# A change to a kernel

A Trainium2 kernel in raw Bass. Each change is traced through the code before it is run; then its result is given, and at the end why.

## The inputs

From the reference program:

~~~python
D_MODEL = 1024
BATCH = 1
SEQ = 512
DEPTH = 2
DEC_BATCH = 8
DEC_SEQ = 16
PAST_LEN = 256
CHUNK = 64
N_EVEN = (DEPTH + 1) // 2
N_ODD = DEPTH // 2
RMS_EPS = 1e-6
LN_EPS = 1e-5
CONF_DIM = 512
CONF_WIDTH = 31
SSD_HEADS = 8
SSD_HEAD_DIM = 64
SSD_DIM = SSD_HEADS * SSD_HEAD_DIM
SSD_STATE = 128
SSD_GROUPS = 2
SSD_CONV = 4
SSD_XBC = SSD_DIM + 2 * SSD_GROUPS * SSD_STATE
SSD_CHUNK = CHUNK
EV_PROJ = 2 * CONF_DIM + SSD_DIM + SSD_XBC + SSD_HEADS
EV_MIX = CONF_DIM + SSD_DIM
SC_DIM = 512
SC_WIDTH = 3
FOX_HEADS = 8
FOX_HEAD_DIM = 64
FOX_DIM = FOX_HEADS * FOX_HEAD_DIM
Q_BLOCK = 128
OD_PROJ = 3 * SC_DIM + 3 * FOX_DIM + FOX_HEADS
OD_MIX = SC_DIM + FOX_DIM
MEM_TOKENS = 256
MEM_HEADS = 4
MEM_HEAD_DIM = 128
MEM_DIM = MEM_HEADS * MEM_HEAD_DIM
FFN_DIM = -(-8 * D_MODEL // (3 * 256)) * 256
kernel_name = 'hybrid_stream_encoder_step'
~~~

The reference program's inputs, by name, type and shape:

~~~text
x_prompt: float32 [1, 512, 1024]
x_sample: float32 [8, 16, 1024]
state_conf_conv: float32 [1, 8, 30, 512]
state_ssd_conv: float32 [1, 8, 3, 1024]
state_ssd: float32 [1, 8, 8, 64, 128]
state_sconv: float32 [1, 8, 2, 512]
cache_fox_k: float32 [1, 8, 256, 8, 64]
cache_fox_v: float32 [1, 8, 256, 8, 64]
cache_fox_logf: float32 [1, 8, 256, 8]
cache_mem_k: float32 [2, 8, 256, 4, 128]
cache_mem_v: float32 [2, 8, 256, 4, 128]
mem_prompt: float32 [1, 256, 1024]
norm_mix_g: float32 [2, 1024]
norm_cross_g: float32 [2, 1024]
norm_mem_g: float32 [2, 1024]
norm_ffn_g: float32 [2, 1024]
ev_w_in: float32 [1, 1024, 2568]
ev_w_out: float32 [1, 1024, 1024]
conf_dw_w: float32 [1, 31, 512]
conf_dw_b: float32 [1, 512]
conf_ln_g: float32 [1, 512]
conf_ln_b: float32 [1, 512]
ssd_conv_w: float32 [1, 4, 1024]
ssd_conv_b: float32 [1, 1024]
ssd_dt_bias: float32 [1, 8]
ssd_a_log: float32 [1, 8]
ssd_d: float32 [1, 8]
ssd_norm_g: float32 [1, 512]
od_w_in: float32 [1, 1024, 3080]
od_w_out: float32 [1, 1024, 1024]
sconv_w: float32 [1, 3, 512]
fox_q_norm_g: float32 [1, 64]
fox_k_norm_g: float32 [1, 64]
fox_f_bias: float32 [1, 8]
xa_wq: float32 [2, 1024, 512]
xa_wk: float32 [2, 1024, 512]
xa_wv: float32 [2, 1024, 512]
xa_wo: float32 [2, 512, 1024]
xa_q_norm_g: float32 [2, 128]
xa_k_norm_g: float32 [2, 128]
ffn_w1: float32 [2, 1024, 2816]
ffn_w3: float32 [2, 1024, 2816]
ffn_w2: float32 [2, 2816, 1024]
~~~

## The kernel

This version passes the check below. Parts that the changes do not touch are left out, as marked.

~~~python
from contextlib import ExitStack
import numpy as np
import concourse.bass as bass
from concourse import mybir
F32 = mybir.dt.float32
F32R = mybir.dt.float32r
ALU = mybir.AluOpType
ACT = mybir.ActivationFunctionType
AX_X = mybir.AxisListType.X
P = 128
D = 1024
KD = D // P
SEQ, REQ, STEP = 512, 8, 16
NS = REQ * STEP
T = SEQ + NS
PAST = 256
HID = 2816
KH = HID // P
HALF = KH // 2
KS = 6
CONF, CW = 512, 31
XBC, XW = 1024, 4
SC, SW = 512, 3
NH = 8
HD = 64
MH, MT = 4, 256
CPROMPT, CREQ = CW - 1 + SEQ, CW - 1 + STEP
CONF_ROW = CPROMPT + REQ * CREQ
XPROMPT, XREQ = XW - 1 + SEQ, XW - 1 + STEP
XBC_ROW = XPROMPT + REQ * XREQ
SPROMPT, SREQ = SW - 1 + SEQ, SW - 1 + STEP
SC_ROW = SPROMPT + REQ * SREQ
NCH = T // P
NSEG = SEQ // P + REQ
KALL = PAST + STEP
NEG = -1e30
RING = 4
WCH = 2048
# ... lines 39 to 43 left out
for _n, _w in (("ident", P), ("ones", P), ("half", P), ("cmask", P), ("lmask", P), ("smask", P),
               ("d8", NH), ("sel", 4 * P), ("nd16", P), ("req", REQ), ("negwin", 240), ("r16", P), ("m16", STEP)):
    _place(CONST, _n, _w)
PAR = {}
for _n, _w in (("mix0", KD), ("mix1", KD), ("cross0", KD), ("cross1", KD), ("mem0", KD), ("mem1", KD),
               ("ffn0", KD), ("ffn1", KD), ("cw", 4 * CW), ("cb", 4), ("lng", 4), ("lnb", 4),
               ("xw", KD * XW), ("xb", KD), ("gn", 4), ("sw", 4 * SW), ("fq", 1), ("fk", 1),
               ("xq0", 1), ("xq1", 1), ("xk0", 1), ("xk1", 1), ("dskip", 4),
               ("dtb", 1), ("alog", 1), ("fb", 1), ("wdt", KD * NH), ("wf", KD * NH)):
    _place(PAR, _n, _w)
SCAN_TILES = 5 * (NCH - 1) + 4 + REQ
TILE = {}
# ... lines 56 to 62 stand in the diff
TILE0 = {k: v[0] for k, v in TILE.items() if k != "_"}
APPLIED, NORM, _a, _m = {}, [], 0, 0
for _n, _c in ([("mix0", 8), ("mem", 16)] + [(f"mk{l}.{j}", 0) for l in range(2) for j in range(4)]
               + [("mean", 4), ("var", 4), ("gn0", 2), ("gn1", 2), ("cross0", 8)]
               + [(f"q0.{j}", 1) for j in range(4)] + [("ffn0", 8), ("mix1", 8)]
# ... lines 68 to 70 left out
    APPLIED[_n] = _a
# ... lines 72 to 79 left out
CHUNKS, CHUNK, PIECE0 = [], {}, {"_": 0}
def _chunks(name, count, width, ends):
    CHUNK[name] = len(CHUNKS)
    CHUNKS.extend(("w_" + name, i, width, ends(i)) for i in range(count))
def _pairs(tile):
    return lambda i: TILE0[tile] + 2 * i + 2
def _cross_ffn(l):
    _chunks("q" + l, 2, WCH, _pairs("q" + l))
    _chunks("wo" + l, 4, 4 * 256, _pairs("wo" + l))
    for half in "ab":
        for name in ("up" + l + half, "down" + l + half):
            PIECE0[name] = PIECE0["_"]
            count, width = (HALF, WCH) if name[0] == "u" else (KD, HALF * P)
            PIECE0["_"] += 2 * count
            _chunks(name, count, width, lambda i: -(PIECE0[name] + 2 * i + 2))
_chunks("glu", 4, WCH, _pairs("glu"))
for _l in "01":
    _chunks("mk" + _l, 2, WCH, _pairs("mk" + _l))
    _chunks("mv" + _l, 2, WCH, lambda i, t="mv" + _l: TILE0[t] + 2)
_chunks("xbc", 4, WCH, _pairs("xbc"))
# ... lines 100 to 109 stand in the diff
NFOX = 4 * NH + REQ
NX = 10
SCALE_X = 128 ** -0.5
def build(nc, dram):
    ctx = ExitStack()
    with ctx:
        def sb(name, shape):
            return ctx.enter_context(nc.sbuf_tensor(name, shape, F32))
        def sem(name):
            return ctx.enter_context(nc.semaphore(name))
        const = sb("const", [P, CONST["_"]])
        par = sb("par", [P, PAR["_"]])
        def cst(name, rows=P):
            o, n = CONST[name]
            return const[0:rows, o:o + n]
        def pr(name, i=0, rows=P):
            o = PAR[name][0] + i
            return par[0:rows, o:o + 1]
# ... lines 128 to 132 left out
        tmp = work[:, 2:4, :]
        mkT = sb("mkT", [P, LAYERS, MH, MT])
        mv = sb("mv", [P, LAYERS, 2, 512])
        small = sb("small", [P, 8])
        stats = sb("stats", [P, 2, 8])
        csend = sb("csend", [NH, NSEG])
        cdiag = sb("cdiag", [NH, NSEG, NH])
# ... lines 140 to 148 stand in the diff
        assert 2 * KD * T + 2 * HALF * T + 4 * KD * P <= KD * T + ARENA
        class Region:
            def __init__(self, at=0):
                self.at = at
            def __call__(self, *shape, rows=P):
                n = int(np.prod(shape))
                v = arena[0:rows, self.at:self.at + n]
                self.at += n
                assert self.at <= ARENA, self.at
                names = "abcd"[:len(shape)]
                if len(shape) > 1:
                    v = v.rearrange(f"p ({' '.join(names)}) -> p {' '.join(names)}",
                                    **{c: s for c, s in zip(names[1:], shape[1:])})
                return v
# ... lines 163 to 180 left out
        Lm = r(NH, P)
        ysc = r(4, P)
        assert r.at <= scan_room
        r = Region(scan_room + 4 * T)
        Pm = r(NH, P)
# ... lines 186 to 207 stand in the diff
        xkc = r(4, 2, MH, MT)
        xvc = r(4, 2, 2, 512)
        xqb = r(REQ, 320)
        wf = work[:, :, :].rearrange("p a b -> p (a b)")
        fP = wf[:, 0:3 * 512].rearrange("p (b m) -> p b m", b=3)
# ... lines 213 to 215 left out
        G = [ctx.enter_context(nc.psum_tensor(f"G{i}", [P, 1024], F32)) for i in range(2)]
        S = ctx.enter_context(nc.psum_tensor("S", [P, 2, 512], F32))
        Q = ctx.enter_context(nc.psum_tensor("Q", [P, 2, 512], F32))
        QF = Q[:, :, :].rearrange("p a b -> p (a b)")
        HT = T // 2
# ... lines 221 to 226 stand in the diff
        chunk_in = [sem(f"chunk_in{i}") for i in range(RING)]
        tile_done = sem("tile_done")
        read = [sem(f"read{i}") for i in range(2)]
        S_done, Q_done = sem("S_done"), sem("Q_done")
        S_read = [sem(f"S_read{i}") for i in range(2)]
        Q_read = [sem(f"Q_read{i}") for i in range(2)]
        act_self, dve_self = sem("act_self"), sem("dve_self")
        sq_ready, sq_used = sem("sq_ready"), sem("sq_used")
        added = sem("added")
        stat_read, rstd_ready = sem("stat_read"), sem("rstd_ready")
        applied = sem("applied")
        mk_applied, pool_self = sem("mk_applied"), sem("pool_self")
        small_ready, outs = sem("small_ready"), sem("outs")
        conv, xconv, xbc_done = sem("conv"), sem("xconv"), sem("xbc_done")
        mixed = sem("mixed")
        dt_abs, dt_log, cs_ready, de_ready = map(sem, ("dt_abs", "dt_log", "cs_ready", "de_ready"))
        state_in, xdte_ready, gated, hT_zero = map(sem, ("state_in", "xdte_ready", "gated", "hT_zero"))
        fdif_ready = sem("fdif_ready")
        neg_ready, prob_ready, qblk_ready = map(sem, ("neg_ready", "prob_ready", "qblk_ready"))
        keys_in = [sem(f"keys_in{i}") for i in range(2)]
        values_in = [sem(f"values_in{i}") for i in range(2)]
        xcache_in = [sem(f"xcache_in{i}") for i in range(4)]
        sc_in, flog_in, f_abs, f_log, f_ready, fcum_ready, gbc = map(
            sem, ("sc_in", "flog_in", "f_abs", "f_log", "f_ready", "fcum_ready", "gbc"))
        block = ctx.enter_context(nc.Block())
        CONV_OUTS = 8 + 16
        SCAN_OUTS = CONV_OUTS + 2 + 2
        ODD_OUTS = SCAN_OUTS + 8 + 3
        def tile_wait(eng, n):
            eng.wait_ge(tile_done, n + 1)
        def read_wait(eng, n):
            eng.wait_ge(read[n % 2], n // 2 + 1)
        def padded(buf, j, pad, prompt, req, off):
            a = buf[:, j, off:off + SEQ]
            b = buf[:, j, prompt:prompt + REQ * req].rearrange("p (r t) -> p r t", r=REQ)
            return a, b[:, :, off:off + STEP]
# ... lines 263 to 275 stand in the diff
        def _(sp):
            sp.dma_start(const[:, :], dram["const"]).then_inc(const_in, 16)
            for k in range(0, KD, 2):
                sp.dma_start(x[:, k:k + 2, :], dram["x"][:, k:k + 2, :]).then_inc(x_in[k // 2], 16)
            sp.dma_start(par[:, :], dram["par"]).then_inc(par_in, 16)
            def load(c, idx, free):
                array, _, width, _ = CHUNKS[c]
                if free is not None:
                    done, count = free
                    sp.wait_ge(done, count)
                sp.dma_start(ring[:, c % RING, 0:width], dram[array][idx].rearrange("a p n -> (a p) n"))\
                    .then_inc(chunk_in[c % RING], 16)
            def slot_free(c):
                if c < RING:
                    return None
                count = CHUNKS[c - RING][3]
                return (tile_done, count) if count > 0 else (split, -count)
# ... lines 293 to 299 stand in the diff
                    loops = count // RING
                    with sp.Fori(1, loops) as i:
                        for u in range(RING):
                            load(c + u, bass.ds(i * RING + u, 1),
                                 (split, i * (2 * RING) + (PIECE0[name] + 2 * (u + 1 - RING))))
# ... lines 305 to 311 left out
        def _(pool):
            stores = [0]
            def store(dst, src):
                pool.dma_start(dst, src).then_inc(outs, 16)
                stores[0] += 1
            def stores_landed():
                pool.wait_ge(outs, 16 * stores[0])
# ... lines 319 to 353 left out
            read_wait(pool, TILE0["scan"] + 5 * (NCH - 1) - 1)
# ... lines 355 to 358 left out
            stores_landed()
            assert stores[0] == SCAN_OUTS
            def cross_caches(l, after):
                tile_wait(pool, after)
                for n in range(4):
# ... lines 364 to 373 stand in the diff
                    pool.wait_ge(S_done, 2 * NCH + NX + 4 * NH + rq - 1)
                pool.dma_start(kc[:, rq % 2], dram["fox_k"][rq]).then_inc(keys_in[rq % 2], 16)
            def fox_values(rq):
                if rq >= 2:
                    tile_wait(pool, TILE0["fo"] + 4 * NH + rq - 2)
                pool.dma_start(vc[:, rq % 2], dram["fox_v"][rq]).then_inc(values_in[rq % 2], 16)
            for rq in range(2):
                fox_keys(rq)
                fox_values(rq)
            pool.wait_ge(sc_in, 16 * 4)
            for j in range(4):
                read_wait(pool, TILE0["cgu"] + 2 * j + 1)
                store(dram["o_sc_p"][:, j], cgu[:, j, SEQ:SEQ + SW - 1])
                store(dram["o_sc_s"][:, j], cgu[:, j, SPROMPT:].rearrange(
                    "p (r t) -> p r t", r=REQ)[:, :, STEP:])
            pool.wait_ge(applied, APPLIED["fqk.7"])
            store(dram["o_fk"], fqk[:, 4:8, :])
            for c in range(NCH):
                read_wait(pool, TILE0["fv"] + c)
            store(dram["o_fv"], fv)
            pool.wait_ge(f_ready, 1)
            store(dram["o_fl"], fl)
# ... lines 396 to 409 left out
        def _(pe):
# ... lines 411 to 417 left out
            def begin(n, before=None):
                pe.wait_ge(read[n % 2], n // 2 if before is None else before)
                return G[n % 2]
            def project(n, wslot, col, KT, rhs, cols=256, width=T, normed=None):
                out = begin(n)
                wide = min(512, width)
                for k in range(KT):
                    if normed is not None:
                        pe.wait_ge(applied, normed + k)
                    w = ring[:, wslot, k * cols + col:k * cols + col + P]
                    first, last = k == 0, k == KT - 1
                    m = mm(out[:, 0:wide], w, rhs(k)[:, 0:wide], first, last)
# ... lines 430 to 436 stand in the diff
                pe.wait_ge(split, p + 1)
                for k in range(KT):
# ... lines 439 to 445 stand in the diff
                                   k == 0 and start == 0 and wpart + xpart == 0,
                                   stop and k == KT - 1 and wpart == 1)
                m.then_inc(tile_done if stop else half_used, 1)
            def rows(buf):
                return lambda k: buf[:, k, :]
            def stat(k, tiles, ones, width=T, src=None):
                if k == 0:
                    pe.wait_ge(stat_read, nstat[0])
                    for b in range(2):
                        pe.wait_ge(Q_read[b], nQ[b])
                    nstat[0] += 1
                if src is None:
                    pe.wait_ge(sq_ready, nready[0] + 1)
                    src = sq[:, nready[0] % 2, :]
                    nready[0] += 1
                wide = min(512, width)
                m = mm(QF[:, 0:wide], ones, src[:, 0:wide], k == 0, k == tiles - 1)
                if width > 512:
                    m = mm(QF[:, 512:width], ones, src[:, 512:width], k == 0, k == tiles - 1)
                m.then_inc(sq_used, 1)
# ... lines 466 to 473 left out
            def projections(name, tiles, KT, rhs, cols=256, after=None, norm=None):
                normed = APPLIED[norm] - KD + 1 if norm else None
                for n in range(tiles):
                    if n % 2 == 0:
                        s = chunk(CHUNK[name] + n // 2)
                    project(TILE0[name] + n, s, n % 2 * P, KT, rhs, cols=cols, normed=None if n else normed)
                    if after:
                        after(n)
            def residual_stat(norms):
                pe.wait_ge(added, SUM_ADDS * (norms + 1))
# ... lines 484 to 494 stand in the diff
                m.then_inc(tile_done, 1)
            def frame_major(n, lhs, sa, sc):
                out = begin(n)
                for k in range(KD):
# ... lines 499 to 502 left out
                m.then_inc(tile_done, 1)
            for k in range(KD):
                stat(k, KD, ones)
            projections("glu", 8, KD, rows(h), norm="mix0",
                        after=lambda n: n == 1 and [stat(k, KD, ones, MT) for k in range(KD)])
# ... lines 508 to 527 left out
            for v in range(2):
                for c in range(NCH):
                    at = (v * NCH + c) * NH
                    m = nc.tensor.transpose(out[:, at:at + NH], dtb[:, 1 + v, c * P:(c + 1) * P],
                                            ident[0:NH, 0:NH])
            m.then_inc(tile_done, 1)
# ... lines 534 to 541 left out
            for c in range(NCH):
# ... lines 543 to 583 left out
                if run:
                    pe.wait_ge(state_in, 16)
                    for rq in range(REQ):
                        for j in range(4):
                            at = SEQ + rq * STEP
# ... lines 589 to 611 left out
            def cross_and_ffn(l):
# ... lines 613 to 643 left out
                def values(it):
# ... lines 645 to 647 left out
                    for sl in range(2):
# ... lines 649 to 655 left out
                        for e in range(2):
                            for hh in range(MH):
                                at = e * 64 + hh * STEP
# ... lines 659 to 662 left out
                    m.then_inc(tile_done, 1)
# ... lines 664 to 674 left out
                for half in "ab":
                    t0, p0 = TILE0[f"up{l}{half}"], PIECE0[f"up{l}{half}"]
# ... lines 677 to 682 left out
                    t0, p0 = TILE0[f"down{l}{half}"], PIECE0[f"down{l}{half}"]
                    read_wait(pe, t0 - 2 * HALF + 2 * KS - 1)
                    def down(j, i=0, before=None):
                        n, p = t0 + j, i * 4 + (p0 + 2 * j)
                        split_product(n, 0, p, KS, gs, before=before, stop=False)
                        read_wait(pe, t0 - 1)
                        split_product(n, 1, p + 1, HALF - KS, gs, start=KS)
                    with pe.Fori(0, KD // 2) as i:
                        for j in range(2):
                            down(j, i, before=i + (t0 + j) // 2)
                if l == 0:
                    residual_stat(2)
            pe.wait_ge(mixed, 4)
# ... lines 696 to 712 stand in the diff
            def fox_scores(it):
                b = it % 2
                fill_S(b)
                if it < 4 * NH:
# ... lines 717 to 725 left out
                else:
                    rq = it - 4 * NH
                    old, new = S[:, b, 0:PAST], S[:, b, PAST:PAST + P]
                    pe.wait_ge(qblk_ready, 1 + rq + 1)
                    pe.wait_ge(keys_in[rq % 2], 16 * (rq // 2 + 1))
# ... lines 731 to 752 left out
            def fox_values(it):
# ... lines 754 to 763 left out
                else:
                    rq = it - 4 * NH
                    pe.wait_ge(values_in[rq % 2], 16 * (rq // 2 + 1))
# ... lines 767 to 771 left out
                m.then_inc(tile_done, 1)
            for it in range(NFOX + 3):
                if it < NFOX:
                    fox_scores(it)
                if 2 <= it <= NFOX + 1:
                    fox_transposes(it - 2)
                if it >= 3:
# ... lines 779 to 785 stand in the diff
            nsq, nsum, nstat, nself = [0], [0], [0], [0]
            def A(*a, **k):
                return nc.scalar.activation(*a, **k)
            def own(ins):
                ins.then_inc(act_self, 1)
                nself[0] += 1
                act.wait_ge(act_self, nself[0])
            def square(src, width=T):
                if nsq[0] >= 2:
                    act.wait_ge(sq_used, SUMMED[nsq[0] - 2])
                A(sq[:, nsq[0] % 2, 0:width], src, ACT.Square).then_inc(sq_ready, 1)
                nsq[0] += 1
            def sums(tiles):
# ... lines 799 to 801 left out
                if m >= 2:
                    by_pool, count = NORM[m - 2]
                    act.wait_ge(mk_applied if by_pool else applied, count)
                nstat[0] += 1
                return rstd[:, m % 2, :]
            def inv_std(tiles, scale, eps=0, width=T):
                r = sums(tiles)[:, 0:width]
                A(r, QF[:, 0:width], ACT.Ln, scale=scale, bias=small[:, eps:eps + 1]).then_inc(stat_read, 1)
                act.wait_ge(stat_read, nstat[0])
                A(r, r, ACT.Exp, scale=-0.5).then_inc(rstd_ready, 1)
# ... lines 812 to 823 stand in the diff
                        inv_std(1, scale, width=width)
                inv_std(1, scale, width=width)
            def high_part(name, u, s, done, count, i=0):
                c = CHUNK[name] + u
                if s == 0:
                    act.wait_ge(chunk_in[c % RING], i * 16 + 16 * (c // RING + 1))
                act.wait_ge(done, count)
                src, hi, _ = piece(name, u, s)
                A(hi, src, ACT.Copy).then_inc(high, 1)
            def residual_square(norms, n, j):
# ... lines 834 to 836 left out
                else:
                    act.wait_ge(added, SUM_ADDS * norms + max(1, j - 2))
                    A(sq[:, nsq[0] % 2, :], x[:, j, :], ACT.Square).then_inc(sq_ready, 1)
# ... lines 840 to 851 left out
            t0 = TILE0["glu"]
            for j in range(4):
                if j >= 2:
                    read_wait(act, t0 + 2 * (j - 2) + 1)
# ... lines 856 to 922 left out
            def cross_and_ffn(l):
# ... lines 924 to 926 left out
                def exps(it):
# ... lines 928 to 930 left out
                    for sl in range(2):
                        m = A(xP[:, it % 3, sl, :], S[:, b, sl * MT:(sl + 1) * MT], ACT.Exp, scale=SCALE_X,
                              bias=stats[:, b, 2 + sl:3 + sl], accum_out=stats[:, b, 4 + sl:5 + sl])
                    m.then_inc(S_read[b], 1)
                def turned(it):
                    b, i = it % 2, first + it
                    act.wait_ge(Q_done, 2 * NCH + i + 1)
                    if it >= 2:
                        tile_wait(act, TILE0[f"xo{l}"] + it - 2)
# ... lines 940 to 948 left out
                for k in range(KD):
                    act.wait_ge(h_raw, KD * l + k + 1)
                    A(hs[:, 0, k, :], raw_tile(k), ACT.Copy).then_inc(h_hi, 1)
                def gate(j, n, step=0):
                    act.wait_ge(read[(n + 1) % 2], step * RING + (n - 3) // 2 + 1)
                    act.wait_ge(tile_done, step * (2 * RING) + n + 1)
                    A(tmp[:, j % 2, :], GF[n % 2], ACT.Silu).then_inc(read[n % 2], 1)
                for half in "ab":
                    up, down = f"up{l}{half}", f"down{l}{half}"
                    t0 = TILE0[up]
                    def tiles(u, i=0):
# ... lines 960 to 970 left out
                    for j in range(KD):
                        nxt = (down, j + 1) if j < KD - 1 else (f"up{l}b", 0)
                        if j < KD - 1 or half == "a":
                            high_part(*nxt, 0, half_used, KD * (2 * l + (half == "b")) + j + 1)
                            high_part(*nxt, 1, tile_done, TILE0[down] + j + 1)
                        if l == 0 and half == "b":
                            residual_square(2, TILE0[down] + j, j)
# ... lines 978 to 994 stand in the diff
                b, i, w = it % 2, NX + it, fox_width(it)
                act.wait_ge(neg_ready, i + 1)
                act.wait_ge(Q_done, 2 * NCH + i - 2)
                A(fP[:, it % 3, 0:w], S[:, b, 0:w], ACT.Exp, bias=stats[:, b, 2:3],
                  accum_out=stats[:, b, 4:5]).then_inc(S_read[b], 1)
            def fox_turned(it):
                b, i, w = it % 2, NX + it, fox_width(it)
                act.wait_ge(Q_done, 2 * NCH + i + 1)
                if it >= 2:
                    tile_wait(act, TILE0["fo"] + it - 2)
# ... lines 1005 to 1014 left out
        def _(dve):
            v = nc.vector
            nself, nnorm, nadd = [0], [0], [0]
            def own(ins):
                ins.then_inc(dve_self, 1)
                nself[0] += 1
                dve.wait_ge(dve_self, nself[0])
            def norm(pairs, gain, width=T):
                m = nnorm[0]
                dve.wait_ge(rstd_ready, m + 1)
                for j, (dst, src) in enumerate(pairs):
                    v.scalar_tensor_tensor(out=dst, in0=src, scalar=gain(j), in1=rstd[:, m % 2, 0:width],
                                           op0=ALU.mult, op1=ALU.mult).then_inc(applied, 1)
                nnorm[0] += 1
            def norm_x(name):
                norm([(h[:, k, :], x[:, k, :]) for k in range(KD)], lambda k: pr(name, k))
            def add_residual(name, after=None):
                for j in range(KD):
                    n = TILE0[name] + j
                    tile_wait(dve, n)
# ... lines 1035 to 1052 left out
            def low_part(name, u, s, i=0):
                dve.wait_ge(high, i * (2 * RING) + (PIECE0[name] + 2 * u + s + 1))
                src, hi, lo = piece(name, u, s)
                v.tensor_tensor(lo, src, hi.bitcast(F32), ALU.subtract).then_inc(split, 1)
# ... lines 1057 to 1084 left out
            dst = [d for j in range(4) for d in (acc[:, j, 0:SEQ], runs(acc[:, j, SEQ:T]))]
            for i, d in enumerate(dst):
                src = padded(aglu, i // 2, 0, CPROMPT, CREQ, 0)[i % 2]
                v.tensor_scalar(d, src, pr("cw", i // 2 * CW), pr("cb", i // 2), ALU.mult, ALU.add)\
                    .then_inc(conv, 1)
            with dve.Fori(1, CW) as w:
                for i, d in enumerate(dst):
                    j = i // 2
                    if i % 2 == 0:
                        src = aglu[:, j, bass.ds(w, SEQ)]
                    else:
                        src = aglu[:, j, CPROMPT:].rearrange("p (r t) -> p r t", r=REQ)[:, :, bass.ds(w, STEP)]
# ... lines 1097 to 1214 left out
            def cross_and_ffn(l):
# ... lines 1216 to 1221 left out
                for hh in range(MH):
                    ins = v.tensor_copy(xqb[:, :, hh * 80:hh * 80 + STEP], runs(xq[:, hh, SEQ:T]))
# ... lines 1224 to 1239 left out
                def results(it):
# ... lines 1241 to 1243 left out
                    if it < 8:
                        qt, hh = it // 2, 2 * (it % 2)
                        ins = v.tensor_copy(xo[:, hh:hh + 2, qt * P:(qt + 1) * P],
                                            o[:, 0:2 * P].rearrange("p (s q) -> p s q", s=2))
                    else:
                        for sl in range(2):
                            at = SEQ + (2 * (it - 8) + sl) * 2 * STEP
                            for e in range(2):
                                src = o[:, sl * P + e * 64:sl * P + e * 64 + 64]
                                ins = v.tensor_copy(xo[:, :, at + e * STEP:at + (e + 1) * STEP],
# ... lines 1254 to 1265 left out
                for k in range(KD + 1):
# ... lines 1267 to 1271 left out
                    if k:
                        dve.wait_ge(h_hi, KD * l + k)
                        v.tensor_tensor(hs[:, 1, k - 1, :], raw_tile(k - 1), hs[:, 0, k - 1, :].bitcast(F32),
                                        ALU.subtract).then_inc(applied, 1)
                nnorm[0] += 1
                gf = gs[:, :, :, :].rearrange("p a k t -> p a (k t)")
                def gated_tile(j, n, step=0):
                    at = bass.ds(step * (RING * T) + j * T, T)
                    raw, hi, lo = tmp[:, j % 2, :], gf[:, 0, at], gf[:, 1, at]
                    own = step * (2 * RING) + (nself[0] + 2 * j)
                    dve.wait_ge(read[n % 2], step * RING + n // 2 + 1)
                    dve.wait_ge(tile_done, step * (2 * RING) + n + 2)
                    v.tensor_tensor(raw, raw, GF[(n + 1) % 2], ALU.mult).then_inc(dve_self, 1)
                    dve.wait_ge(dve_self, own + 1)
                    v.tensor_copy(hi, raw).then_inc(dve_self, 1)
                    dve.wait_ge(dve_self, own + 2)
                    v.tensor_tensor(lo, raw, hi.bitcast(F32), ALU.subtract).then_inc(read[(n + 1) % 2], 1)
                for half in "ab":
                    up, down = f"up{l}{half}", f"down{l}{half}"
                    t0 = TILE0[up]
                    def tiles(u, i=0):
# ... lines 1293 to 1302 left out
                    for j in range(KD):
# ... lines 1304 to 1308 left out
                        tile_wait(dve, n)
                        v.tensor_tensor(x[:, j, :], x[:, j, :], GF[n % 2], ALU.add).then_inc(read[n % 2], 1)
                        if l == 0 and half == "b":
                            add_square(down, j)
                        if split_next:
                            low_part(*nxt, 1)
# ... lines 1315 to 1320 stand in the diff
                tile_wait(dve, n + 1)
# ... lines 1322 to 1366 stand in the diff
            def head_factors(hh):
# ... lines 1368 to 1381 stand in the diff
                head_factors(hh)
            def fox_queries(rq):
                b = rq % 2
                if rq >= 2:
                    dve.wait_ge(S_done, 2 * NCH + NX + 4 * NH + rq - 1)
                for e in range(2):
                    half = slice(64 * e, 64 * e + 64)
# ... lines 1389 to 1396 left out
            def fox_maxima(it):
                b, i = it % 2, NX + it
                dve.wait_ge(S_done, 2 * NCH + i + 1)
                own(v.tensor_reduce(stats[:, b, 0:1], S[:, b, 0:fox_width(it)], AX_X, ALU.max))
                v.tensor_scalar(stats[:, b, 2:3], stats[:, b, 0:1], -1.0, None, ALU.mult).then_inc(neg_ready, 1)
            def fox_normalise(it):
                b, i, w = it % 2, NX + it, fox_width(it)
                dve.wait_ge(S_read[b], NCH + i // 2 + 1)
# ... lines 1405 to 1407 left out
            def fox_results(it):
                n = TILE0["fo"] + it
                tile_wait(dve, n)
                if it < 4 * NH:
                    hh, qt = FOX_ITEMS[it]
                    half = slice(64 * (hh % 2), 64 * (hh % 2) + 64)
                    ins = v.tensor_copy(h[half, 4 + hh // 2, qt * P:(qt + 1) * P], G[n % 2][half, 0:P])
                else:
                    at = SEQ + (it - 4 * NH) * STEP
                    for e in range(2):
                        half = slice(64 * e, 64 * e + 64)
                        ins = v.tensor_copy(h[half, 4:8, at:at + STEP],
                                            G[n % 2][half, 0:P].rearrange("p (j c) -> p j c", j=4)
# ... lines 1421 to 1426 stand in the diff
                    fox_maxima(it)
                if it < 4 * NH and it % 4 == 0 and 2 <= it // 4 + 1 < NH:
                    head_factors(it // 4 + 1)
                if 1 <= it <= NFOX:
# ... lines 1431 to 1439 left out
def _weights(w, width=256):
# ... lines 1441 to 1466 left out
def kernel(**inputs):
# ... lines 1468 to 1482 left out
    taps = lambda w: w.reshape(w.shape[0], -1, P).transpose(2, 1, 0).reshape(P, -1)
# ... lines 1484 to 1490 left out
    put("sw", taps(a["sconv_w"][0]))
    put("fq", np.tile(a["fox_q_norm_g"][0], 2)[:, None])
    put("fk", np.tile(a["fox_k_norm_g"][0], 2)[:, None])
# ... lines 1494 to 1531 left out
        for i, half in enumerate("ab"):
# ... lines 1533 to 1555 left out
    fk = r["o_fk"].transpose(2, 1, 0).reshape(T, NH, HD)
    fv = r["o_fv"].transpose(1, 0, 2).reshape(T, NH, HD)
    fl = r["o_fl"].T
# ... lines 1559 to 1571 left out
~~~

## The check

Each version is built for the chip and then run in the instruction-level simulator with its race detector on. The run must end, and the outputs must be finite and agree with the reference within bounds. A version can fail by a data race, a semaphore race, a deadlock, NaN or inf, wrong values, a read of memory that it has not written, or a refusal by the build. The simulator fills memory that was never written with NaN and refuses most reads of bytes that still belong to an earlier tile.

## Change 1, to the kernel above

~~~diff
--- before.py
+++ after.py
@@ -56,7 +56,7 @@
 for _n, _c in (("glu", 8), ("mk0", 4), ("mv0", 2), ("mk1", 4), ("mv1", 2), ("xbc", 8), ("dt", 1), ("z", 4),
                ("tok", 2), ("scan", SCAN_TILES), ("evout", 8),
                ("q0", 4), ("xo0", 10), ("wo0", 8), ("up0a", KH), ("down0a", 8), ("up0b", KH), ("down0b", 8),
-               ("cgu", 8), ("f", 1), ("gb", 4), ("fqk", 8), ("fv", NCH),
+               ("f", 1), ("fv", NCH), ("cgu", 8), ("gb", 4), ("fqk", 8),
                ("fo", 4 * NH + REQ), ("odout", 8),
                ("q1", 4), ("xo1", 10), ("wo1", 8), ("up1a", KH), ("down1a", 8), ("up1b", KH), ("down1b", 8)):
     _place(TILE, _n, _c)
@@ -100,10 +100,11 @@
 _chunks("z", 2, WCH, _pairs("z"))
 _chunks("evout", 4, WCH, _pairs("evout"))
 _cross_ffn("0")
-_chunks("cgu", 4, WCH, _pairs("cgu"))
-_chunks("gb", 2, WCH, _pairs("gb"))
-_chunks("fqk", 4, WCH, _pairs("fqk"))
 _chunks("fv", 2, WCH, lambda i: TILE0["fv"] + NCH)
+for _n, _c in (("cgu", 4), ("gb", 2), ("fqk", 4)):
+    PIECE0[_n] = PIECE0["_"]
+    PIECE0["_"] += 2 * _c
+    _chunks(_n, _c, WCH, lambda i, p=PIECE0[_n]: -(p + 2 * i + 2))
 _chunks("odout", 4, WCH, _pairs("odout"))
 _cross_ffn("1")
 FOX_ITEMS = [(h, qt) for h in range(NH) for qt in range(4)]
@@ -140,9 +141,14 @@
         decay = sb("decay", [P, NSEG, NH])
         toks = sb("toks", [P, 2, NCH, NH])
         ARENA = 24064
-        with nc.sbuf_tensor("h", [P, KD, T], F32) as h:
-            with nc.sbuf_tensor("arena", [P, ARENA], F32) as arena:
-                pass
+        with nc.sbuf_tensor("front", [P, KD * T + ARENA], F32) as front:
+            h = front[:, 0:KD * T].rearrange("p (k t) -> p k t", k=KD)
+            arena = front[:, KD * T:]
+        CGU_AT, HS1_AT = KD * T // 2, KD * T // 2 + 4 * SC_ROW
+        with ExitStack() as over:
+            over.enter_context(nc.sbuf_tensor("gated_rows", [P, HS1_AT], F32))
+            hs1 = over.enter_context(nc.sbuf_tensor("h1_split", [P, 2, KD, T], F32R))
+            ws1 = over.enter_context(nc.sbuf_tensor("w1_split", [P, 2, 2, KD * P], F32R))
         hs = ctx.enter_context(nc.sbuf_tensor("h_split", [P, 2, KD, T], F32R))
         gs = ctx.enter_context(nc.sbuf_tensor("g_split", [P, 2, HALF, T], F32R))
         ws = ctx.enter_context(nc.sbuf_tensor("w_split", [P, 2, 2, KD * P], F32R))
@@ -186,22 +192,25 @@
         Ee = r(4, P)
         assert r.at <= xbcc_at
         r = Region()
-        cgu = r(4, SC_ROW)
-        cacc = r(4, T)
+        cacc = h[:, 0:4, :]
+        cgu = front[:, CGU_AT:HS1_AT].rearrange("p (j s) -> p j s", j=4)
+        r = Region(HS1_AT - KD * T + 2 * KD * T + 4 * KD * P)
         fqk = r(8, T)
         fv = r(NCH, 512)
+        fcp = r(SEQ, rows=NH)
+        fl = r(T, rows=NH)
+        fx = r(T, rows=NH)
+        split_end = HS1_AT + KD * T + 4 * KD * P
+        r = Region(HS1_AT - KD * T)
         kc = r(2, 4, PAST)
         vc = r(2, 2, 512)
         qblk = r(2, 640)
-        flog_at = r.at
         flog = r(REQ, KALL, rows=NH)
+        fcr = r(REQ, KALL, rows=NH)
+        fqd = r(2, NH, STEP, rows=NH)
         BR = 32 + NH
-        fdif = arena[:, flog_at:flog_at + 4 * SEQ].rearrange("p (b f s) -> p b f s", b=2, f=2)
-        assert 4 * SEQ <= REQ * KALL
-        fcr = r(REQ, KALL, rows=NH)
-        fcp = r(SEQ, rows=NH)
-        fl = r(T, rows=NH)
-        fqd = r(2, NH, STEP, rows=NH)
+        fdif = r(2, 2, SEQ)
+        assert r.at <= split_end
         r = Region()
         xq = r(4, T)
         xo = r(4, T)
@@ -221,6 +230,7 @@
         GF = [G[i][:, 512 - HT:512 + HT] for i in range(2)]
         high, split = sem("high"), sem("split")
         half_used = sem("half_used")
+        h1_hi, h1_split = sem("h1_hi"), sem("h1_split")
         h_raw, h_hi = sem("h_raw"), sem("h_hi")
         const_in, par_in, mem_in, pads_in = map(sem, ("const_in", "par_in", "mem_in", "pads_in"))
         x_in = [sem(f"x_in{i}") for i in range(KD // 2)]
@@ -263,13 +273,14 @@
         def raw_tile(k):
             return (tmp, sq)[k // 2 % 2][:, k % 2, :]
         def piece(name, u, s):
-            up = name[0] == "u"
+            up, buf = name[0] != "d", ws if name[0] in "ud" else ws1
             w = ring[:, (CHUNK[name] + u) % RING, 0:WCH if up else HALF * P]\
                 .rearrange("p (k n) -> p k n", k=KD if up else HALF)
             src = w[:, :, s * P:(s + 1) * P] if up else w[:, s * KS:HALF if s else KS]
             KT = src.shape[1]
-            parts = [ws[:, s, part, 0:KT * P].rearrange("p (k n) -> p k n", k=KT) for part in range(2)]
+            parts = [buf[:, s, part, 0:KT * P].rearrange("p (k n) -> p k n", k=KT) for part in range(2)]
             return src, parts[0], parts[1]
+        PIECES1 = [(name, j // 2, j % 2) for name, n in (("cgu", 8), ("gb", 4), ("fqk", 8)) for j in range(n)]
         def runs(ap):
             return ap.rearrange("p (r t) -> p r t", r=REQ)
         @block.sync
@@ -293,7 +304,7 @@
             c = 0
             while c < len(CHUNKS):
                 name, idx = CHUNKS[c][0][2:], CHUNKS[c][1]
-                if name in PIECE0:
+                if name.startswith(("up", "down")):
                     count = HALF if name[0] == "u" else KD
                     for u in range(RING):
                         load(c + u, slice(u, u + 1), slot_free(c + u))
@@ -364,10 +375,25 @@
                     pool.dma_start(xkc[:, n], dram["mem_k"][l, n]).then_inc(xcache_in[n], 16)
                     pool.dma_start(xvc[:, n], dram["mem_v"][l, n]).then_inc(xcache_in[n], 16)
             cross_caches(0, TILE0["evout"])
-            tile_wait(pool, TILE0["cgu"])
+            for k in range(KD):
+                pool.wait_ge(h1_hi, k + 1)
+                nc.gpsimd.tensor_tensor(hs1[:, 1, k, :], h[:, k, :], hs1[:, 0, k, :].bitcast(F32), ALU.subtract)\
+                    .then_inc(h1_split, 1)
+            def low_part(q):
+                pool.wait_ge(high, PIECE0["cgu"] + q + 1)
+                name, u, s = PIECES1[q]
+                src, hi, lo = piece(name, u, s)
+                nc.gpsimd.tensor_tensor(lo, src, hi.bitcast(F32), ALU.subtract).then_inc(split, 1)
+            low_part(0)
+            low_part(1)
+            pool.wait_ge(h1_split, KD)
+            tile_wait(pool, TILE0["fv"] + NCH - 1)
             for j in range(4):
                 pool.dma_start(cgu[:, j, SPROMPT:].rearrange("p (r t) -> p r t", r=REQ)[:, :, 0:SW - 1],
                                dram["sc_state"][:, j]).then_inc(sc_in, 16)
+            for q in range(2, len(PIECES1)):
+                low_part(q)
+            tile_wait(pool, TILE0["fqk"] + 7)
             pool.dma_start(flog[:, :, 0:PAST], dram["fox_logf"]).then_inc(flog_in, 16)
             def fox_keys(rq):
                 if rq >= 2:
@@ -430,7 +456,7 @@
                     if width > 512:
                         m = mm(out[:, 512:width], w, rhs(k)[:, 512:width], first, last)
                 m.then_inc(tile_done, 1)
-            def split_product(n, slot, p, KT, rhs, before=None, normed=None, start=0, stop=True):
+            def split_product(n, slot, p, KT, rhs, weights=ws, before=None, normed=None, start=0, stop=True):
                 if start == 0:
                     begin(n, before)
                 out = GF[n % 2]
@@ -439,7 +465,7 @@
                     if normed is not None:
                         pe.wait_ge(applied, normed + k)
                     for wpart, xpart in ((0, 0), (0, 1), (1, 0)):
-                        w = ws[:, slot, wpart, k * P:(k + 1) * P]
+                        w = weights[:, slot, wpart, k * P:(k + 1) * P]
                         for f in range(2):
                             fr = slice(f * HT, (f + 1) * HT)
                             m = mm(out[:, fr], w, rhs[:, xpart, start + k, fr],
@@ -484,11 +510,13 @@
                 nready[0] += KD - 1
                 stat(0, 2, ones, src=rstd[:, nstat[0] % 2, :])
                 stat(1, 2, ones)
-            def narrow(name, wname):
+            def narrow(name, wname, normed=None):
                 out = begin(TILE0[name])
                 pe.wait_ge(par_in, 16)
                 o = PAR[wname][0]
                 for k in range(KD):
+                    if normed is not None:
+                        pe.wait_ge(applied, normed + k)
                     w = par[:, o + k * NH:o + (k + 1) * NH]
                     mm(out[0:NH, 0:512], w, h[:, k, 0:512], k == 0, k == KD - 1)
                     m = mm(out[0:NH, 512:T], w, h[:, k, 512:T], k == 0, k == KD - 1)
@@ -696,17 +724,22 @@
             pe.wait_ge(applied, APPLIED["gn1"])
             projections("evout", 8, KD, rows(h))
             cross_and_ffn(0)
-            projections("cgu", 8, KD, rows(h), norm="mix1")
-            narrow("f", "wf")
-            projections("gb", 4, KD, rows(h))
-            projections("fqk", 8, KD, rows(h), after=lambda n: n and stat(0, 1, cst("half")))
-            stat(0, 1, cst("half"))
+            narrow("f", "wf", APPLIED["mix1"] - KD + 1)
             sa, sc = chunk(CHUNK["fv"]), chunk(CHUNK["fv"] + 1)
             for c in range(NCH):
                 frame_major(TILE0["fv"] + c, lambda k: h[:, k, c * P:(c + 1) * P], sa, sc)
+            pe.wait_ge(h1_split, KD)
+            t0, p0 = TILE0["cgu"], PIECE0["cgu"]
+            with pe.Fori(0, 6) as i:
+                for j in range(2):
+                    split_product(t0 + j, j, i * 2 + (p0 + j), KD, hs1, ws1, before=i + (t0 + j) // 2)
+            t0, p0 = TILE0["fqk"], PIECE0["fqk"]
+            for j in range(8):
+                split_product(t0 + j, j % 2, p0 + j, KD, hs1, ws1)
+                if j:
+                    stat(0, 1, cst("half"))
+            stat(0, 1, cst("half"))
             pe.wait_ge(applied, APPLIED["fqk.7"])
-            read_wait(pe, TILE0["fv"] + NCH - 2)
-            read_wait(pe, TILE0["fv"] + NCH - 1)
             pe.wait_ge(fcum_ready, 1)
             pe.wait_ge(stat_read, nstat[0])
             nd16 = cst("nd16", NH)
@@ -779,7 +812,7 @@
                     fox_values(it - 3)
             read_wait(pe, TILE0["fo"] + NFOX - 2)
             read_wait(pe, TILE0["fo"] + NFOX - 1)
-            projections("odout", 8, KD, lambda k: (cacc if k < 4 else h)[:, k, :])
+            projections("odout", 8, KD, rows(h))
             cross_and_ffn(1)
         @block.scalar
         def _(act):
@@ -812,12 +845,14 @@
             def residual_inv_std(tiles):
                 A(small[:, 5:6], small[:, 2:3], ACT.Ln)
                 inv_std(tiles, 1.0 / D)
-            def evacuate(dst, n, func=ACT.Copy, width=T):
+            def evacuate(dst, n, func=ACT.Copy, width=T, out=G):
                 tile_wait(act, n)
-                A(dst, G[n % 2][:, 0:width], func).then_inc(read[n % 2], 1)
-            def head_norms(dst, n0, tiles, scale, width=T):
+                A(dst, out[n % 2][:, 0:width], func).then_inc(read[n % 2], 1)
+            def head_norms(dst, n0, tiles, scale, width=T, out=G, after=None):
                 for j in range(tiles):
-                    evacuate(dst(j), n0 + j, width=width)
+                    evacuate(dst(j), n0 + j, width=width, out=out)
+                    if after:
+                        after(j)
                     read_wait(act, n0 + j)
                     square(dst(j), width)
                     if j:
@@ -978,17 +1013,31 @@
             residual_squares(0, "evout")
             cross_and_ffn(0)
             residual_inv_std(2)
+            for k in range(KD):
+                act.wait_ge(applied, APPLIED["mix1"] - KD + k + 1)
+                A(hs1[:, 0, k, :], h[:, k, :], ACT.Copy).then_inc(h1_hi, 1)
             t0 = TILE0["cgu"]
+            def high_part1(q):
+                if q < len(PIECES1):
+                    high_part(*PIECES1[q], tile_done, t0 + max(0, q - 1))
+            for q in range(2):
+                name, u, s = PIECES1[q]
+                high_part(name, u, s, tile_done, TILE0["down0b"] + KD)
+            act.wait_ge(f_abs, 1)
+            own(A(fx, fx, ACT.Exp, scale=-1.0))
+            A(fx, fx, ACT.Ln, bias=small[0:NH, 2:3]).then_inc(f_log, 1)
+            for c in range(NCH):
+                evacuate(fv[:, c, :], TILE0["fv"] + c, width=512)
             for j in range(4):
                 if j >= 2:
                     read_wait(act, t0 + 2 * (j - 2) + 1)
-                evacuate(tmp[:, j % 2, :], t0 + 2 * j)
-            act.wait_ge(f_abs, 1)
-            own(A(tmp[0:NH, 1, :], tmp[0:NH, 1, :], ACT.Exp, scale=-1.0))
-            A(tmp[0:NH, 1, :], tmp[0:NH, 1, :], ACT.Ln, bias=small[0:NH, 2:3]).then_inc(f_log, 1)
-            head_norms(lambda j: fqk[:, j, :], TILE0["fqk"], 8, 1.0 / HD)
-            for c in range(NCH):
-                evacuate(fv[:, c, :], TILE0["fv"] + c, width=512)
+                evacuate(tmp[:, j % 2, :], t0 + 2 * j, out=GF)
+                high_part1(2 * j + 2)
+                high_part1(2 * j + 3)
+            for q in range(8, 12):
+                high_part1(q + 2)
+            head_norms(lambda j: fqk[:, j, :], TILE0["fqk"], 8, 1.0 / HD, out=GF,
+                       after=lambda j: high_part1(14 + j))
             def fox_width(it):
                 return (FOX_ITEMS[it][1] + 1) * P if it < 4 * NH else 384
             def fox_exps(it):
@@ -1315,6 +1364,34 @@
             add_residual("evout")
             cross_and_ffn(0)
             norm_x("mix1")
+            n = TILE0["f"]
+            tile_wait(dve, n)
+            v.tensor_scalar(fl, G[n % 2][0:NH, 0:T], pr("fb", 0, NH), None, ALU.add).then_inc(read[n % 2], 1)
+            read_wait(dve, n)
+            v.scalar_tensor_tensor(out=fx, in0=fl, scalar=-1.0, in1=fl, op0=ALU.mult, op1=ALU.max)\
+                .then_inc(f_abs, 1)
+            dve.wait_ge(f_log, 1)
+            v.scalar_tensor_tensor(out=fl, in0=fl, scalar=0.0, in1=fx, op0=ALU.min, op1=ALU.subtract)\
+                .then_inc(f_ready, 1)
+            dve.wait_ge(f_ready, 1)
+            own(v.tensor_tensor_scan(out=fcp, data0=one.broadcast_to([NH, SEQ]), data1=fl[:, 0:SEQ], initial=0.0,
+                                     op0=ALU.mult, op1=ALU.add))
+            taps = [0]
+            def short_conv(j):
+                dve.wait_ge(sc_in, 16 * 4)
+                read_wait(dve, TILE0["cgu"] + 2 * j + 1)
+                for w in range(SW):
+                    for i in range(2):
+                        out = (cacc[:, j, 0:SEQ], runs(cacc[:, j, SEQ:T]))[i]
+                        src = padded(cgu, j, 0, SPROMPT, SREQ, w)[i]
+                        if w == 0:
+                            ins = v.tensor_scalar(out, src, pr("sw", j * SW), None, ALU.mult)
+                        else:
+                            dve.wait_ge(gbc, taps[0] - 1)
+                            ins = v.scalar_tensor_tensor(out=out, in0=src, scalar=pr("sw", j * SW + w), in1=out,
+                                                         op0=ALU.mult, op1=ALU.add)
+                        ins.then_inc(gbc, 1)
+                        taps[0] += 1
             for j in range(4):
                 n = TILE0["cgu"] + 2 * j
                 read_wait(dve, n)
@@ -1322,45 +1399,19 @@
                 if j == 0:
                     v.memset(cgu[:, :, 0:SW - 1], 0.0)
                 a, b = padded(cgu, j, SW - 1, SPROMPT, SREQ, SW - 1)
-                v.tensor_tensor(a, tmp[:, j % 2, 0:SEQ], G[(n + 1) % 2][:, 0:SEQ], ALU.mult)
-                v.tensor_tensor(b, runs(tmp[:, j % 2, SEQ:T]), runs(G[(n + 1) % 2][:, SEQ:T]), ALU.mult)\
+                v.tensor_tensor(a, tmp[:, j % 2, 0:SEQ], GF[(n + 1) % 2][:, 0:SEQ], ALU.mult)
+                v.tensor_tensor(b, runs(tmp[:, j % 2, SEQ:T]), runs(GF[(n + 1) % 2][:, SEQ:T]), ALU.mult)\
                     .then_inc(read[(n + 1) % 2], 1)
-            n = TILE0["f"]
-            tile_wait(dve, n)
-            v.tensor_scalar(tmp[0:NH, 0, :], G[n % 2][0:NH, 0:T], pr("fb", 0, NH), None, ALU.add)\
-                .then_inc(read[n % 2], 1)
-            read_wait(dve, n)
-            v.scalar_tensor_tensor(out=tmp[0:NH, 1, :], in0=tmp[0:NH, 0, :], scalar=-1.0, in1=tmp[0:NH, 0, :],
-                                   op0=ALU.mult, op1=ALU.max).then_inc(f_abs, 1)
-            dve.wait_ge(sc_in, 16 * 4)
-            read_wait(dve, TILE0["cgu"] + 5)
-            read_wait(dve, TILE0["cgu"] + 7)
-            done = 0
-            for w in range(SW):
-                for i in range(8):
-                    j = i // 2
-                    out = (cacc[:, j, 0:SEQ], runs(cacc[:, j, SEQ:T]))[i % 2]
-                    src = padded(cgu, j, 0, SPROMPT, SREQ, w)[i % 2]
-                    if w == 0:
-                        ins = v.tensor_scalar(out, src, pr("sw", j * SW), None, ALU.mult)
-                    else:
-                        dve.wait_ge(gbc, done - 7)
-                        ins = v.scalar_tensor_tensor(out=out, in0=src, scalar=pr("sw", j * SW + w), in1=out,
-                                                     op0=ALU.mult, op1=ALU.add)
-                    ins.then_inc(gbc, 1)
-                    done += 1
-            dve.wait_ge(f_log, 1)
-            v.scalar_tensor_tensor(out=fl, in0=tmp[0:NH, 0, :], scalar=0.0, in1=tmp[0:NH, 1, :],
-                                   op0=ALU.min, op1=ALU.subtract).then_inc(f_ready, 1)
-            dve.wait_ge(f_ready, 1)
-            dve.wait_ge(flog_in, 16)
-            own(v.tensor_copy(flog[:, :, PAST:KALL], runs(fl[:, SEQ:T])))
-            v.tensor_tensor_scan(out=fcp, data0=one.broadcast_to([NH, SEQ]), data1=fl[:, 0:SEQ], initial=0.0,
-                                 op0=ALU.mult, op1=ALU.add)
-            for rq in range(REQ):
-                ins = v.tensor_tensor_scan(out=fcr[:, rq, :], data0=one.broadcast_to([NH, KALL]), data1=flog[:, rq, :],
-                                           initial=0.0, op0=ALU.mult, op1=ALU.add)
-            own(ins)
+                if j:
+                    short_conv(j - 1)
+            short_conv(3)
+            dve.wait_ge(gbc, taps[0])
+            for j in range(4):
+                n = TILE0["gb"] + j
+                tile_wait(dve, n)
+                v.tensor_tensor(cacc[:, j, :], cacc[:, j, :], GF[n % 2], ALU.mult).then_inc(read[n % 2], 1)
+            for j in range(8):
+                norm([(fqk[:, j, :],) * 2], lambda _: small[:, 4:5] if j < 4 else pr("fk"))
             own(v.memset(fdif, 0.0))
             v.memset(fdif[32:BR, :, 0, :], -1.0)
             v.memset(fdif[0:NH, :, 1, :], 1.0).then_inc(fcum_ready, 1)
@@ -1368,14 +1419,14 @@
                 one_hot = cst("d8", NH)[:, hh:hh + 1]
                 v.tensor_scalar(fdif[0:NH, hh % 2, 0, :], fcp, one_hot, None, ALU.mult)
                 v.tensor_scalar(fdif[32:BR, hh % 2, 1, :], fcp, one_hot, None, ALU.mult).then_inc(fdif_ready, 1)
-            v.memset(qblk, 0.0)
-            dve.wait_ge(gbc, done)
-            for j in range(4):
-                n = TILE0["gb"] + j
-                tile_wait(dve, n)
-                v.tensor_tensor(cacc[:, j, :], cacc[:, j, :], G[n % 2][:, 0:T], ALU.mult).then_inc(read[n % 2], 1)
-            for j in range(8):
-                norm([(fqk[:, j, :],) * 2], lambda _: small[:, 4:5] if j < 4 else pr("fk"))
+            def request_sums():
+                v.memset(qblk, 0.0)
+                dve.wait_ge(flog_in, 16)
+                own(v.tensor_copy(flog[:, :, PAST:KALL], runs(fl[:, SEQ:T])))
+                for rq in range(REQ):
+                    ins = v.tensor_tensor_scan(out=fcr[:, rq, :], data0=one.broadcast_to([NH, KALL]),
+                                               data1=flog[:, rq, :], initial=0.0, op0=ALU.mult, op1=ALU.add)
+                own(ins)
             dve.wait_ge(applied, APPLIED["fqk.7"])
             dve.wait_ge(fcum_ready, 1)
             for hh in range(2):
@@ -1421,6 +1472,10 @@
                                             [:, :, STEP * e:STEP * (e + 1)])
                 ins.then_inc(read[n % 2], 1)
             for it in range(NFOX + 3):
+                if it == 8:
+                    request_sums()
+                if it == 3:
+                    dve.wait_ge(outs, 16 * (SCAN_OUTS + 8))
                 if 0 <= it + 1 - 4 * NH < REQ:
                     fox_queries(it + 1 - 4 * NH)
                 if it < NFOX:
~~~

### Trace

1. Inventory of the hunks.
- TILE: `f` and `fv` move ahead of `cgu`, `gb` and `fqk`.
- CHUNKS: fv comes first, then cgu, gb and fqk with PIECE0 entries whose ends count on `split`.
- Memory: `front` holds h and arena; `hs1` and `ws1` overlay it; `cacc` becomes h[:,0:4], cgu starts at 2560, and the fox buffers are re-placed.
- Semaphores: `h1_hi` and `h1_split` are new.
- `piece`: selects ws1; `PIECES1` lists 20 pieces. SP tests for up/down names.
- Pool: low parts, later flog load.
- PE: `weights=` argument, `narrow` with normed, split products for 20 tiles; odout reads h.
- ACT: high parts, `out=GF`, fx.
- DVE: f first, short_conv per j, request_sums at it 8, and a wait on `outs` at it 3.

2. Numbering. TILE0: down0b 149, f 157, fv 158-162, cgu 163-170, gb 171-174, fqk 175-182, fo 183. The sum of the moved tiles is unchanged, so odout stays at 223. PIECE0: layer 0 uses 22+16+22+16 = 76, then cgu 76, gb 84, fqk 88, and layer 1 starts at 104.

3. Space, in 4-byte elements of `front`. SC_ROW = 514+144 = 658, so cgu is 2560..5192. hs1 is 5192..15432 and ws1 15432..19528. In the arena, fqk starts at 14408 (front 19528) and ends at 24648; fv ends at 27208, fcp 27720, fl 28360, fx 29000, below 29184. kc starts at arena 72; vc ends at 4168, qblk 5448, flog 7624, fcr 9800, fqd 10056, fdif 12104, below 14408. 5192*4 = 20768 is a multiple of 32 bytes; what padding the allocator adds beyond that is not printed.

4. Can hs1 or ws1 be written over live layer-0 data? They cover hs and gs. ACT writes hs1 after `applied` for mix1, which needs the rstd built from all down0b sums. ws1 pieces 0 and 1 wait for `TILE0["down0b"] + KD` = 157 tiles. fl and fx cover part of ws, but DVE writes them after tile 157, behind PE's in-order down0b. These are ordered.

5. PE Fori. At i=0, j=0, `before` is 81 for tile 163; i=0, j=1 gives 82 for 164. At i=3, tiles 169 and 170 get 84 and 85. At i=5, tiles 173 and 174 get 86 and 87. Each equals n//2. Pieces run 76..87 and the slot is j, matching q%2. fqk then uses p = 88..95.

6. Is ws1 reused too early? `high_part1(q)` waits tile_done >= 163+q-1, which means tile index q-2 is done. For q=2 it is 164, for q=13 it is 175, for q=19 it is 181. The same slot's previous user is exactly that tile. Pool's low part follows through `high` >= 76+q+1, with increments only from ACT.

7. Do DVE and Pool increments of `split` mix? Pool's first needs high 77, raised only after down0b, for which PE already waited on every DVE increment up to 76. DVE's 105th follows fqk and fox, hence Pool's 104th. The counts stay separated. SP frees a raw ring slot on the low part, which itself follows the high part, so the ring reads are finished.

8. Could the new interleaving deadlock? cgu2 and cgu3 replace fv0 and fv1, which need only fv tiles. ACT's pieces 0 and 1 need cgu0, which replaces down0b chunk 6. Tile 164 needs 162 read by ACT; 166 needs 164 read by DVE, whose j=0 gate has no wait on sc_in. short_conv(0) waits sc_in, issued by Pool before low_part(2). gb tiles are read after short_conv(3). In fqk, piece 13+j is issued after evacuation j-1, before tile j+1 wants it, and stat(j-1) comes after tile j. No cycle appears.

9. Accesses to h. The memset of cgu pads follows tile 164, and PE waited `h1_split` before 163, so ACT, Pool and PE no longer read h. Pool's sc_state DMA waits h1_split 8 and tile 162. The `GF` views replace `G` for all split tiles in ACT and DVE. Pool's subtract touches only SBUF, so the PSUM ban does not apply.

10. short_conv on DVE: at taps 2 the wait is 1, covering tap 0; at taps 4 the wait is 3, covering tap 2; the next j starts afresh. fcp is closed by `own`. fcr is closed by `own` in request_sums, ahead of the qblk_ready increments for requests. The dropped read_wait on fv is covered by begin(163) and begin(164), which need reads of 161 and 162. flog's load waits tile 182, so hs1 is free.

11. What protects cgu from fox_results? cgu now shares h[:,4:8], which fox_results writes. Pool's eight `store(...)` calls still read cgu by DMA. DVE has `dve.wait_ge(outs, 16 * (SCAN_OUTS + 8))` at it == 3. SCAN_OUTS is 28, so the target is 576.

12. Can other increments supply 576? stores_landed() brought outs to 448 earlier. Pool then issues eight sc stores, up to 576, then only `pool.wait_ge(applied, APPLIED["fqk.7"])` and `store(dram["o_fk"], ...)`, then read_wait on fv and o_fv, then f_ready and o_fl. No stores_landed() stands between them; those lines are all printed. By it 3, applied has long reached fqk.7, so up to eleven stores can be in flight. If seven sc stores give 112 and o_fk gives 16, outs reads 576 while one sc store is unfinished.

13. Does the queue order save this? The Trainium skill, on DMA bandwidth and descriptors, states that each store's +1 writes come from up to 16 engines that finish independently, and that two DMAs sharing one semaphore can meet a wait early with each other's increments. Its ordering follows from the full count of every DMA that can be in flight on that semaphore. Here the wait is on a partial total while later stores can be in flight on the same semaphore, so it is a wait that different increments can meet. DVE would then write h over cgu rows still being read.

14. Remaining places. odout over rows(h) needs cacc (gb reads on `read`) and fox results, both waited. cross_caches(1) and the end of the Pool stream are left out.

15. Weighing. The layout, piece counts and tile parities close. The one fault that printed lines leave open is the `outs` wait at 576 with o_fk, o_fv and o_fl possibly in flight on the same semaphore. The semaphore race is met at the wait, before the data race behind it. The forecast is a semaphore race; the doubt is whether the detector treats the stores of one queue as ordered.

Verdict before the run: it fails with a semaphore race (chance of passing: 33 in 100).

### Result

The version failed with a semaphore race.

~~~text
SemaphoreRace: DVE (I-8694) waits for semaphore $139 outs >= 576, which can be met by Pool (I-540) (incremented it to 464), Pool (I-541) (incremented it to 480), Pool (I-543) (incremented it to 496), Pool (I-544) (incremented it to 512), Pool (I-546) (incremented it to 528), Pool (I-547) (incremented it to 544), Pool (I-549) (incremented it to 560), Pool (I-550) (incremented it to 576) and also by Pool (I-544) (incremented it to 512), Pool (I-546) (incremented it to 528), Pool (I-547) (incremented it to 544), Pool (I-549) (incremented it to 560), Pool (I-550) (incremented it to 576), Pool (I-552) (incremented it to 592), Pool (I-558) (incremented it to 608), Pool (I-560) (incremented it to 624): on hardware the wait may pass after either.
~~~

## Trying a fix

Trace steps 11 to 13 found this fault: the DVE wait for `outs` >= 576 counts Pool's eight `cgu` stores, but I-552, I-558 and I-560, reaching 592 to 624, can replace them. The wait must count all eleven, 16 * `ODD_OUTS` = 624; Pool issues them without needing DVE's iteration 3.

~~~diff
--- before.py
+++ after.py
@@ -1476,5 +1476,5 @@
                     request_sums()
                 if it == 3:
-                    dve.wait_ge(outs, 16 * (SCAN_OUTS + 8))
+                    dve.wait_ge(outs, 16 * ODD_OUTS)
                 if 0 <= it + 1 - 4 * NH < REQ:
                     fox_queries(it + 1 - 4 * NH)
~~~

All eleven stores must land to reach 624, so no other increment printed before that point can stand in, and `fox_results` writes `h` only after the `cgu` reads. `o_fk`, `o_fv` and `o_fl` depend on norms, evacuations and `f_ready` that precede iteration 3, so no deadlock follows. The remaining risk is a later fault in `request_sums` or the second layer's reuse of the arena, and any `outs` increment in left-out lines. Chance of passing: 77 in 100.

The patched version passed the check.

The check confirms that counting all eleven stores cures the race; the patched version was not run on a chip. With it DVE also waits for `o_fk`, `o_fv` and `o_fl`, which do not read `cgu`. "The wait must count all eleven" is too strong, since a semaphore of their own for the eight `cgu` stores would also do. The statement that `fox_results` writes `h` only after the `cgu` reads rests on where the final loop calls it, and that call is in left-out lines.

## Why change 1 failed

A wait for a partial count of DMA increments is safe only if each increment that it did not count is ordered after the wait, or after the increments that it counted. The three later stores had neither order. That two DMAs in flight can fill in for each other on a shared semaphore is in the Trainium skill on DMA bandwidth and descriptors.

Before the change `cgu` lay in the arena apart from `h`, so `fox_results` could not overwrite it.

By that page a chip could pass the wait early and store overwritten rows in `o_sc_p` or `o_sc_s`; not run.

The trace in hindsight. Steps 11 to 13 decided it, and the message confirms their 448, 576 and eleven stores. Step 2 is false in "layer 1 starts at 104": cgu, gb and fqk have 4, 2 and 4 chunks, two pieces each, so 76 + 8 + 4 + 8 = 96. Step 7 carries this on in "DVE's 105th" and "Pool's 104th"; the values are 97th and 96th, and the separation argument still holds. The result settles step 15's doubt: the checker does not take stores of one queue as landing in order. Step 14 named left-out lines; the `fox_results` call in the final loop is also left out.

To carry over. When a change makes an engine wait on a partial count of a shared DMA semaphore, check that each increment the wait does not count is ordered after the wait or after the increments that it counts; otherwise count every DMA that can be in flight, or give the counted ones a semaphore of their own.
